# A change to a kernel

A Trainium2 kernel in raw Bass. Each change is traced through the code before it is run; then its result is given, and at the end why.

## The inputs

From the reference program:

~~~python
D_MODEL = 1024
BATCH = 1
SEQ = 256
DEPTH = 2
HEAD_DIM = 64
MOBA_HEADS = D_MODEL // (2 * HEAD_DIM)
MOBA_BLOCK = 256
MOBA_TOPK = 3
NSA_HEADS = D_MODEL // (2 * HEAD_DIM)
NSA_KV_GROUPS = 2
NSA_HEADS_PER_GROUP = NSA_HEADS // NSA_KV_GROUPS
NSA_CMP_BLOCK = 32
NSA_CMP_STRIDE = 16
NSA_CMP_HIDDEN = 256
NSA_SLC_BLOCK = 64
NSA_TOPN = 16
NSA_WINDOW = 512
NSA_FORCE_SCORE = 1e6
FOX_HEADS = D_MODEL // HEAD_DIM
D_FF = 4 * D_MODEL
REL_BUCKETS = 32
REL_MAX_DISTANCE = 1024
QUERY_BLOCK = 128
SEQ_ALIGN = MOBA_BLOCK
RMS_EPS = 1e-5
NEG_INF = -1e30
MOBA_W = MOBA_HEADS * HEAD_DIM
NSA_W = NSA_HEADS * HEAD_DIM
NSA_KV_W = NSA_KV_GROUPS * HEAD_DIM
EVEN_SPLITS = (MOBA_W, MOBA_W, MOBA_W, NSA_W) + (NSA_KV_W,) * 6 + (3 * NSA_HEADS,)
EVEN_IN = sum(EVEN_SPLITS)
FOX_W = FOX_HEADS * HEAD_DIM
ODD_SPLITS = (FOX_W, FOX_W, FOX_W, FOX_HEADS)
ODD_IN = sum(ODD_SPLITS)
N_BIAS_HEADS = MOBA_HEADS + NSA_HEADS
DEPTH_2 = 1
D_MIX = D_MODEL
D_POOL = D_MIX // 2
Q_BLOCK = 128
def setup_inputs(seed=0):
    out = dict(first_inputs(seed))
    for name, value in second_inputs(seed + 1).items():
        if name != "x":
            out[name + "_2"] = value
    return out
def setup_inputs(seed=0):
    import zlib
    import numpy as np
    out = dict(_drawn_inputs(seed))
    spreads = {}
    factors = {'mix_norm': 5.207,
     'cmp_pos_k': 8.0,
     'final_norm': 2.842,
     'b_ada_2': 2.908,
     'g_ffn1_2': 7.293,
     'g_mix_2': 4.866,
     'pool_scale_2': 6.509,
     'g_ffn2_2': 7.564}
    for name, (base, spread) in spreads.items():
        noise = np.random.default_rng([zlib.crc32(name.encode()), seed]).standard_normal(out[name].shape)
        drawn = base * np.exp(spread * noise) if base else spread * noise
        out[name] = jnp.asarray(drawn.astype(out[name].dtype))
    for name, factor in factors.items():
        out[name] = (out[name] * factor).astype(out[name].dtype)
    return out
~~~

## The kernel

This version passes the check below. Parts that the changes do not touch are left out, as marked.

~~~python
from contextlib import ExitStack
from functools import partial
import numpy as np
import concourse.bass as bass
from concourse import mybir
F32 = mybir.dt.float32
F32R = mybir.dt.float32r
ALU = mybir.AluOpType
ACT = mybir.ActivationFunctionType
AX_X = mybir.AxisListType.X
P = 128
T = 256
TT = T // P
D = 1024
KT = D // P
HD = 64
# ... lines 17 to 19 left out
RING = 4
FF1 = 4096 // T
FF2 = 2816 // T
# ... lines 23 to 37 left out
FIRST = {}
# ... lines 39 to 55 left out
N_HEADS = DIL[1]
CMP_COL = 2 * N_HEADS
class Tick:
    def __init__(self, tag, j, u, part, parts):
        self.tag, self.j, self.u, self.part, self.parts = tag, j, u, part, parts
# ... lines 61 to 63 left out
    def at(self, tag, j, part):
        return (self.tag, self.j, self.part) == (tag, j, part)
# ... lines 66 to 69 left out
    for tag, j, parts, length in units:
        for part in range(2 if tag.startswith("out") and j == 2 else parts):
# ... lines 72 to 91 left out
def close_tiles(ticks, first, tiles_before=0):
    for tick in ticks:
        tick.closed = [tiles_before + (i - first) // 2 for i in tick.pv if i >= first and i % 2 == 1]
    for tick, later, last in reversed(list(zip(ticks, ticks[1:], ticks[2:]))):
# ... lines 96 to 99 left out
GLU_ORDER = ([("A", 0), ("A", 1)] + [f for j in range(FF2 - 1) for f in (("G", j + 1), ("U", j + 1), ("D", j))] + [("D", FF2 - 1)])
# ... lines 101 to 103 left out
EVEN_UNITS = ([("v_even", j, 2, R_LEN) for j in (2, 3)] + [("kcvc", 0, 2, F_LEN), ("kskw", 0, 2, F_LEN), ("nq0", 0, 2, F_LEN),
              ("nq1", 0, 4, F_LEN), ("qm0", 0, 4, F_LEN), ("km0", 0, 4, F_LEN), ("km1", 0, 4, F_LEN), ("qm1", 0, 4, F_LEN)]
              + [("out_even", j, 4, R_LEN) for j in range(3)])
EVEN_TICKS = plan(EVEN_UNITS, spread(EVEN[0], [
    ("nq1", 0, 1), ("nq1", 0, 2), ("nq1", 0, 3), ("qm0", 0, 0), ("qm0", 0, 1), ("qm0", 0, 2), ("qm0", 0, 3),
    ("km0", 0, 0), ("km0", 0, 1), ("km0", 0, 2), ("km0", 0, 3), ("km1", 0, 0), ("km1", 0, 1), ("km1", 0, 2),
    ("km1", 0, 3), ("qm1", 0, 0), ("qm1", 0, 1), ("qm1", 0, 2), ("qm1", 0, 3), ("out_even", 0, 0),
    ("out_even", 0, 1), ("out_even", 0, 2), ("out_even", 0, 3), ("out_even", 1, 0)]))
NSA = 16
CMP_AT = [("nq1", 0, 0), ("nq1", 0, 0), ("qm0", 0, 1), ("qm0", 0, 1)]
CT_AT = [("km1", 0, 3), ("qm1", 0, 0), ("qm1", 0, 1), ("qm1", 0, 2)]
# ... lines 115 to 135 left out
def build(nc, stream, ada, cols, x, c_row, rel_table, rel_pick, dil_bias, pool_mat, b_forget, final_norm, g_final, out):
    ctx = ExitStack()
    with ctx:
        base = [-(-nc.sbuf_base // 64) * 64]
        def place(name, shape, dt=F32, at=None):
            size = -(-int(np.prod(shape[1:])) * 4 // 64) * 64
            if at is None:
# ... lines 143 to 145 left out
        def sem(name):
            return ctx.enter_context(nc.semaphore(name))
# ... lines 148 to 153 left out
        h = place("h", [P, TT, D])
# ... lines 155 to 160 left out
        TILE = 2 * T * 4
        hid_hi = place("hid_hi", [P, 3, 2 * T], F32R, at=q_at)
        hid_lo = place("hid_lo", [P, 3, 2 * T], F32R, at=q_at + 3 * TILE)
# ... lines 164 to 173 left out
        base[0] = V_at + 6 * D * 4
        tok = place("tok", [P, TT, D], at=V_at)
        ada_raw = place("ada_raw", [P, ADA_BUFS, D], at=V_at + 2 * D * 4)
        silu_row = place("silu_row", [P, D], at=V_at + (2 + ADA_BUFS) * D * 4)
        cmpw = place("cmpw", [P, 2, UNIT], at=V_at + 2 * D * 4)
# ... lines 179 to 181 left out
        cum_early = place("cum_early", [P, 16, P], at=V_at + 2 * D * 4)
        dil_b = place("dil_b", [P, HEADS, T], at=bias_at)
        row = place("row", [P, D], at=bias_at + 2 * D * 4)
        gate_row = place("gate_row", [P, D], at=bias_at + 3 * D * 4)
# ... lines 186 to 206 left out
        pc = place("pc", [P, 16, 16])
        low = place("low", [P, CMP_COL + 16])
        den = place("den", [P, CMP_COL + 16])
        wgt = place("wgt", [P, CMP_COL + 16])
# ... lines 211 to 235 left out
        ps = [ctx.enter_context(nc.psum_tensor(f"bank{i}", [P, 512], F32)) for i in range(8)]
        rel_dram = nc.dram_tensor("rel_scratch", (16, REL + 1), F32)
        cum_dram = nc.dram_tensor("cum_scratch", (16, T), F32)
        gate_dram = nc.dram_tensor("gate_scratch", (3, D), F32)
# ... lines 240 to 247 left out
        rel_landed = [sem("rel_landed0"), sem("rel_landed1")]
# ... lines 249 to 251 left out
        unit_used = sem("unit_used")
# ... lines 253 to 262 left out
        sums_done = sem("sums_done")
# ... lines 264 to 287 left out
        ck_done = sem("ck_done")
        kc_hi = sem("kc_hi")
        kc_ready = sem("kc_ready")
        cv_done = sem("cv_done")
        vcmp_ready = sem("vcmp_ready")
        crows = sem("crows")
        crows_sb = sem("crows_sb")
# ... lines 295 to 300 stand in the diff
        scores_done = sem("scores_done")
        logits_ready = sem("logits_ready")
        probs_ready = sem("probs_ready")
        weight_ready = sem("weight_ready")
        probs_scaled = sem("probs_scaled")
        probsT_done = sem("probsT_done")
        probsT_act = sem("probsT_act")
# ... lines 308 to 319 left out
        hid_ready = sem("hid_ready")
# ... lines 321 to 382 left out
        STACKS = {("kskw", 0): (5, True, 4), ("nq0", 0): (7, False, 4), ("nq1", 0): (5, False, 6),
                  ("qm0", 0): (4, False, 0), ("km0", 0): (5, True, 0), ("km1", 0): (4, True, 2), ("qm1", 0): (5, False, 2)}
# ... lines 385 to 389 left out
        NORMS = ["mix0", "mlp0", "mix1", "mlp1", "gf1", "gmix", "gf2", "last"]
# ... lines 391 to 399 left out
        def scaled_parts(name, t):
            if name == "mix0":
                return [("dve", 512), ("dve", D)]
            if t == 0 and name in SHIFTS:
                return [("dve", 512), ("act", 768), ("act", D)]
            if t == 1 and name != "last":
                return [("act", 256), ("act", 512), ("dve", D)]
            return [("act", 256), ("act", 512), ("act", D)]
        def scaled(name, t, c):
            ahead = [part for n in NORMS for k in range(TT) if (NORMS.index(n), k) < (NORMS.index(name), t) for part in scaled_parts(n, k)]
            parts = scaled_parts(name, t)
            last = next(i for i, (_, end) in enumerate(parts) if end > 256 * c)
            who = parts[last][0]
            return who, sum(w == who for w, _ in ahead + parts[:last + 1])
# ... lines 414 to 425 left out
        act_feat_before = {"mlp0": 0, "mlp1": FF1, "glu0": 2 * FF1, "glu1": 2 * FF1 + FF2}
        GLU_BEFORE = {"glu0": 0, "glu1": 2 * (FF2 - 1)}
        CROSS_BEFORE = {"mlp0": -4, "mlp1": 2 * FF1 - 8, "glu0": 4 * FF1 - 10, "glu1": 4 * FF1 + 2 * FF2 - 12}
        HALF_BEFORE = {"mlp0": 0, "mlp1": FF1 - 2, "glu0": 2 * FF1 - 4, "glu1": 2 * FF1 + 2 * FF2 - 6}
        BEGIN = {"mlp0": 0, "mlp1": 1, "glu0": 2, "glu1": 3}
        BEGIN_BANKS = (4, 7)
# ... lines 432 to 435 left out
        def ada_pieces(name, j):
            if name not in ADA_OF:
                return range(0)
            (first, last), j0, n = ADA_OF[name], *{"mlp0": (3, FF1 - 3), "mlp1": (3, FF1 - 5), "glu0": (1, FF2 - 3)}[name]
            if j < j0:
                return range(0)
            return range(first + (last - first) * min(j - j0, n) // n, first + (last - first) * min(j - j0 + 1, n) // n)
        block = ctx.enter_context(nc.Block())
        @block.sync
        def _(sp):
            sp.dma_start(h[:, 0, :], x[0:P, :]).then_inc(x_landed[0], 16)
            sp.dma_start(h[:, 1, :], x[P:T, :]).then_inc(x_landed[1], 16)
            for u in range(N_UNITS):
                if u >= RING:
                    sp.wait_ge(unit_used, u - RING + 1)
                for part in range(2):
                    part_ = slice(HALF * part, HALF * part + HALF)
# ... lines 453 to 462 left out
            for t in range(TT):
                for k in range(2):
                    quarter = slice(512 + 256 * k, 768 + 256 * k)
# ... lines 466 to 472 left out
        def _(pool):
# ... lines 474 to 478 left out
            def scale(first, last):
                for i in range(first, last):
                    pool.wait_ge(weight_ready, i + 1)
                    for t, lo, hi in ((1, 0, 256), (0, 256, 384)):
                        p_ = prob[:, i % 4, lo:hi]
                        gate = 1.0 if heads[i][5] is None else gates[:, t, heads[i][5]:heads[i][5] + 1]
                        ins = pool.tensor_scalar(p_, p_, wgt[:, 2 * i + t:2 * i + t + 1], gate, ALU.mult, ALU.mult)
                    ins.then_inc(probs_scaled, 1)
            def mask(c):
                pool.wait_ge(cum_landed[c], 16)
                four = slice(4 * c, 4 * c + 4)
                tri = pc_("tri", P).unsqueeze(1).to_broadcast([P, 4, P])
                pool.tensor_tensor(cum_early[:, four, :], cum_row[:, four, 0:P], tri, ALU.add).then_inc(masked, 1)
                pool.tensor_tensor(cum_row[:, four, P:T], cum_row[:, four, P:T], tri, ALU.add).then_inc(masked, 1)
            def modulation_weights(first, last):
                for p in range(first, last):
# ... lines 495 to 505 left out
            def store_gate(j):
                pool.wait_ge(gain_ready, j + 1)
                pool.dma_start(bass.AP(gate_dram, j * D, [[KT, P], [1, KT]]), gatec[:, KT * j:KT * j + KT]).then_inc(gate_stored, 16)
            def gate_rows(j):
                pool.wait_ge(gate_stored, 16 * j + 16)
                pool.dma_start(gate_row[:, :], bass.AP(gate_dram, j * D, [[0, P], [1, D]])).then_inc(gate_landed, 16)
# ... lines 512 to 518 left out
            zeros(slice(0, 6), 0)
# ... lines 520 to 528 left out
            zeros(slice(6, 8), 2)
# ... lines 530 to 581 left out
        def _(act):
            steps = [0]
            def chain(ins):
                steps[0] += 1
                ins.then_inc(act_step, 1)
                act.wait_ge(act_step, steps[0])
# ... lines 588 to 737 left out
            def mixer(kind, ticks, extras):
                prev = None
                for tick in ticks:
# ... lines 741 to 752 left out
                    for i in tick.s:
# ... lines 754 to 756 left out
                        for t, lo, hi in ((1, 0, 256), (0, 256, 384)):
                            kk = 2 * i + t
# ... lines 759 to 771 left out
            def begin(name, gated=False):
                u0 = FIRST[name]
                width = T if gated else 2 * T
# ... lines 775 to 793 left out
            def mlp(name):
                u0 = FIRST[name]
                begin(name)
                for n, (kind, j) in enumerate(MLP_ORDER[:-1]):
                    if kind == "R" and j + 2 < FF1:
                        j += 2
                        x = act_feat_before[name] + j
                        act.wait_ge(hid_ready, x * 3 + 2)
# ... lines 802 to 806 left out
                    if kind == "F":
                        x = act_feat_before[name] + j
                        if j > 2:
                            act.wait_ge(hid_ready, (x - 1) * 3 + 2)
# ... lines 811 to 863 left out
            def even_extras(tick):
# ... lines 865 to 888 left out
                if tick.at("km1", 0, 0):
                    act.wait_ge(cshifted, 1)
                    nc.scalar.activation(pc[:, :, 0:15], pc[:, :, 0:15], ACT.Exp, scale=-1.0).then_inc(cprobs, 1)
# ... lines 892 to 947 left out
            for t in range(TT):
                squares("last", t)
                act.wait_ge(gained, t + 1)
                act.wait_ge(inv_ready, NORM["last"] + t + 1)
# ... lines 952 to 959 left out
        def _(dve):
            steps = [0]
            def chain(ins):
                steps[0] += 1
                ins.then_inc(dve_step, 1)
                dve.wait_ge(dve_step, steps[0])
# ... lines 966 to 977 left out
            def add(name, sums, gate, t, k):
                if (t, k) == (1, 1):
                    dve.wait_ge(unit_used, FIRST[sums] + dict(PHASES)[sums])
                else:
                    dve.wait_ge(sums_done, SUMS[sums] + 2 * t + k + 1)
# ... lines 983 to 985 left out
                if gate is None:
                    nc.vector.tensor_tensor(to, ps[bank][:, :], to, ALU.add).then_inc(h_ready, 1)
                else:
                    chain(nc.vector.tensor_tensor(tok[:, t, half], ps[bank][:, :], gate[:, half], ALU.mult))
                    nc.vector.tensor_tensor(to, to, tok[:, t, half], ALU.add).then_inc(h_ready, 1)
            def first_mean(name, t):
                dve.wait_ge(sumsq, squares_before(name, t) + 1)
                nc.vector.tensor_scalar(stat[:, 2, t:t + 1], stat[:, 0, t:t + 1], EPS[name], None, ALU.add).then_inc(mean_ready, 1)
            def inverse_root(name, t, first_taken=False):
# ... lines 995 to 1004 left out
                nc.vector.scalar_tensor_tensor(out=stat[:, 7, t:t + 1], in0=b, scalar=1.5, in1=y, op0=ALU.add, op1=ALU.mult).then_inc(inv_ready, 1)
# ... lines 1006 to 1018 left out
            def two_means(t):
# ... lines 1020 to 1023 left out
                nc.vector.scalar_tensor_tensor(out=f[:, 4:5], in0=f[:, 5:6], scalar=EPS["gf1"], in1=f[:, 2:3],
                                               op0=ALU.mult, op1=ALU.add).then_inc(mean_ready, 1)
# ... lines 1026 to 1030 left out
            def both_norms_root(t):
# ... lines 1032 to 1037 left out
                nc.vector.scalar_tensor_tensor(out=f[:, 12:13], in0=f[:, 7:8], scalar=1.5, in1=f[:, 6:7],
                                               op0=ALU.add, op1=ALU.mult).then_inc(inv_ready, 1)
# ... lines 1040 to 1054 left out
            def turned(name, t, gain, shift=None, chunks=(0, 1, 2, 3), shifts=True):
                ts = slice(t * P, (t + 1) * P)
                for c in chunks:
# ... lines 1058 to 1061 left out
                    if shift is not None:
# ... lines 1063 to 1074 left out
            def gated_turn(name, sums, gain, shift, gate):
                for k in range(2):
                    add(name, sums, gate, 0, k)
# ... lines 1078 to 1080 left out
                add(name, sums, gate, 1, 0)
                turned(name, 0, gain, shift, (0,), False)
                add(name, sums, gate, 1, 1)
# ... lines 1084 to 1092 left out
            def fused_turn(name, sums, gain, shift):
                for k in range(2):
                    add(name, sums, None, 0, k)
# ... lines 1096 to 1101 left out
                add(name, sums, None, 1, 0)
                shift_chunk(name, 0, 1, gain, shift)
                turned(name, 0, gain, shift, (0,), False)
                add(name, sums, None, 1, 1)
# ... lines 1106 to 1115 left out
            def norm_turn(name, sums, gain):
                for k in range(2):
                    add(name, sums, None, 0, k)
                inverse_root(name, 0)
                rest_half()
                add(name, sums, None, 1, 0)
                turned(name, 0, gain, chunks=(0, 1))
                add(name, sums, None, 1, 1)
# ... lines 1124 to 1128 left out
            def stack(key, halves_=(0, 1)):
                bank, keys, tile = STACKS[key]
                for b in halves_:
                    dve.wait_ge(feat_hi, 2 * STACK_NO[key] + b + 1)
                    rows_ = slice(HD * b, HD * b + HD)
                    src = ps[bank][rows_, :].rearrange("p (a b) -> p a b", a=2)
                    hi = (k_two if keys else q_two)[rows_, tile:tile + 2, b, :]
                    dst = k_lo2[rows_, tile:tile + 2, b, :] if keys else q_two[HD * (1 - b):HD * (1 - b) + HD, tile:tile + 2, b, :]
                    ins = nc.vector.scalar_tensor_tensor(out=dst, in0=src, scalar=1.0 if keys else -0.125, in1=hi.bitcast(F32),
# ... lines 1138 to 1143 left out
            def mixer(kind, ticks, extras):
                prev = None
                for tick in ticks:
                    for i in tick.s:
# ... lines 1148 to 1151 left out
                        for t, lo, hi in ((1, 0, 256), (0, 256, 384)):
                            kk = 2 * i + t
                            ins = nc.vector.tensor_tensor_reduce(
                                logit[:, i % 2, lo:hi], ps[BANK_S][:, lo:hi], bias(t),
                                1.0, 4 * BIG, ALU.add, ALU.min, low[:, kk:kk + 1])
                        ins.then_inc(logits_ready, 1)
                    stacks = prev is not None and prev.part == prev.parts - 1 and (prev.tag, prev.j) in STACKS
# ... lines 1159 to 1170 left out
                    for i in tick.s:
                        dve.wait_ge(probs_ready, i + 1)
                        nc.vector.reciprocal(wgt[:, 2 * i:2 * i + 2], den[:, 2 * i:2 * i + 2]).then_inc(weight_ready, 1)
                    extras(tick)
                    if prev is not None:
# ... lines 1176 to 1181 left out
            def sums(to, slot, banks, taken, before, done):
                for nt, bank in enumerate(banks):
                    dve.wait_ge(taken, before + nt + 1)
                    nc.vector.tensor_tensor(to[:, nt * T:(nt + 1) * T], ps[bank][:, 0:T], cross[:, slot, nt, :], ALU.add).then_inc(done, 1)
            def hidden_part(x, slot):
                dve.wait_ge(hid_ready, x * 3 + 1)
                nc.vector.tensor_copy(hid_hi[:, slot, :], hid_f[:, :]).then_inc(hid_ready, 1)
                dve.wait_ge(hid_ready, x * 3 + 2)
                nc.vector.tensor_tensor(hid_lo[:, slot, :], hid_f[:, :], hid_hi[:, slot, :].bitcast(F32),
                                        ALU.subtract).then_inc(hid_ready, 1)
            def last_norm(t, k):
                half = slice(512 * k, 512 * k + 512)
                nc.vector.scalar_tensor_tensor(out=h[:, t, half], in0=h[:, t, half], scalar=fin[:, t, 13:14], in1=row[:, half],
                                               op0=ALU.mult, op1=ALU.mult).then_inc(h_final, 1)
            def gains(names):
                for name in names:
                    j = ("gf1", "gmix", "gf2").index(name)
                    g = gainc[:, KT * j:KT * j + KT]
                    cols_ = slice(3 * j * KT, 3 * j * KT + 3 * KT)
                    dve.wait_ge(ada_done, 3 * j * KT + 3 * KT)
                    chain(nc.vector.tensor_tensor(modc[:, cols_], modc[:, cols_], pc_("b_ada", 3 * KT, 3 * j * KT), ALU.add))
                    chain(nc.vector.tensor_scalar(g, modc[:, 3 * j * KT + KT:3 * j * KT + 2 * KT], 1.0, None, ALU.add))
                    if name == "gf1":
                        chain(nc.vector.tensor_tensor(g, g, pc_("final", KT), ALU.mult))
# ... lines 1206 to 1208 left out
            def modulation_column(p):
                dve.wait_ge(ada_landed[p % ADA_BUFS], 16 * (p // ADA_BUFS + 1))
                part = ada_raw[:, p % ADA_BUFS, :]
                nc.vector.tensor_tensor_reduce(part, part, silu_row[:, :], 1.0, 0.0, ALU.mult, ALU.add,
                                               modc[:, p:p + 1]).then_inc(ada_done, 1)
            def begin(name, gated=False):
                for t in range(TT):
                    dve.wait_ge(row_act, 2 * BEGIN[name] + t + 1)
                    rows_ = hid_act[:, 1 + t, 0:(T if gated else 2 * T)]
                    nc.vector.tensor_tensor(rows_, rows_, ps[BEGIN_BANKS[t]][:, T:2 * T] if gated else rows_, ALU.mult).then_inc(hid_rows, 1)
                    for half in range(((3, 1) if gated else (4, 0))[t]):
                        rest_half()
                for n, bank in enumerate(HIDDEN_BANKS[name]):
                    dve.wait_ge(act_feat, act_feat_before[name] + n + 1)
                    nc.vector.tensor_tensor(hid_lo[:, n, :], ps[bank][:, :], hid_hi[:, n, :].bitcast(F32), ALU.subtract).then_inc(hid_ready, 3)
            def mlp(name):
                u0, x0 = FIRST[name], act_feat_before[name]
                begin(name)
                for n, (kind, j) in enumerate(MLP_ORDER[:-1]):
                    if n >= 2:
                        advance(u0 + n + 3)
                    if kind == "F":
                        x = x0 + j
# ... lines 1232 to 1234 left out
                        sums(hid_act[:, j % 3, :], 0, MLP_BANKS[j % 2], crossed, CROSS_BEFORE[name] + 2 * j, hid_ready)
# ... lines 1236 to 1240 left out
                        nc.vector.tensor_tensor(hid_lo[:, j % 3, :], hid_f[:, :], hid_hi[:, j % 3, :].bitcast(F32),
                                                ALU.subtract).then_inc(hid_ready, 1)
                        if (name, j) == ("mlp1", FF1 - 2):
                            gains(("gf1", "gmix"))
            def glu(name):
                u0, x0 = FIRST[name], act_feat_before[name]
                begin(name, True)
                for n, (kind, j) in enumerate(GLU_ORDER[:-1]):
                    if n >= 2:
                        advance(u0 + n + 3)
                    if kind == "G":
                        sums(hid_act[:, j % 3, :], 0, GATE_BANKS, crossed, CROSS_BEFORE[name] + 2 * j, gate_summed)
                    if kind == "U":
                        x = x0 + j
                        dve.wait_ge(hid_ready, x * 3)
                        sums(hid_f[:, :], 1, UP_BANKS, up_crossed, GLU_BEFORE[name] + 2 * (j - 1), up_summed)
                        dve.wait_ge(up_summed, GLU_BEFORE[name] + 2 * j)
                        dve.wait_ge(act_feat, x + 1)
                        if j >= 3:
                            dve.wait_ge(unit_used, u0 + GLU_ORDER.index(("D", j - 3)) + 1)
                        nc.vector.tensor_tensor(hid_f[:, :], hid_act[:, j % 3, :], hid_f[:, :], ALU.mult).then_inc(hid_ready, 1)
# ... lines 1262 to 1264 left out
                        if (name, j) == ("glu0", FF2 - 2):
# ... lines 1266 to 1272 left out
            chain(nc.vector.memset(stat[:, 9, :], 1.0))
            dve.wait_ge(x_landed[0], 16)
            chain(nc.vector.tensor_tensor_reduce(tok[:, 0, 512:D], h[:, 0, 512:D], h[:, 0, 512:D], 1.0 / D, 0.0, ALU.mult, ALU.add,
# ... lines 1276 to 1296 left out
            def even_extras(tick):
                if tick.at("qm1", 0, 0):
                    dve.wait_ge(rel_landed[1], 16)
                if tick.at("kcvc", 0, 0):
                    values("even", (0,))
                    dve.wait_ge(gates_exp, 1)
                    chain(nc.vector.tensor_scalar(gates[:, :, :], gates_e[:, :, :], 1.0, None, ALU.add))
# ... lines 1304 to 1310 stand in the diff
                    chain(nc.vector.tensor_copy(pc[:, 8:16, 0:15], rel_late(31, 15)))
                if tick.at("kskw", 0, 1) or tick.at("nq0", 0, 0):
                    v = 0 if tick.tag == "kskw" else 1
                    pos = pc_("pos", 16, 16 * v)
                    if v == 0:
                        nc.vector.tensor_reduce(four_rows[:, :], ident.rearrange("p (g n) -> p n g", g=4), AX_X, ALU.add)
                        nc.vector.memset(blk[:, :, :, 30:32], 0.0)
                    dve.wait_ge(par_landed, 16)
                    if v == 0:
# ... lines 1320 to 1322 left out
                        chain(ins)
                    dve.wait_ge(pairs_taken, v + 1)
                    for g in range(2):
                        src = bass.AP(pair, v * 512 + g * T, [list(pair[:, v, g, 0:1].ap[0]), [2, 16], [16, 15]])
                        dst = blk[:, v, :, 15 * g:15 * g + 15]
                        ins = nc.vector.tensor_tensor(dst, src, pos.unsqueeze(2).to_broadcast([P, 16, 15]), ALU.add)
                    ins.then_inc(blocks_ready, 1)
                for v, where in enumerate((("qm0", 0, 1), ("km0", 0, 2))):
                    if tick.at(*where):
                        dve.wait_ge(hidden_exp, v + 1)
                        e = hidc_e[:, v, :, 0:30]
                        chain(nc.vector.tensor_scalar(e, e, 1.0, None, ALU.add))
                        chain(nc.vector.reciprocal(e, e))
# ... lines 1336 to 1341 left out
                if tick.at("km0", 0, 3):
                    dve.wait_ge(cscores, 1)
                    s4 = ps[2][:, :].rearrange("p (a c b) -> p a c b", a=16, c=2)
                    for part in range(2):
                        chain(nc.vector.tensor_tensor(pc[:, :, 0:15], s4[:, :, part, 0:15], pc[:, :, 0:15], ALU.add))
                    lo_ = low[:, CMP_COL:CMP_COL + 16]
                    chain(nc.vector.tensor_reduce(lo_, pc[:, :, 0:15], AX_X, ALU.min))
                    nc.vector.tensor_tensor(pc[:, :, 0:15], pc[:, :, 0:15], lo_.unsqueeze(2).to_broadcast([P, 16, 15]),
                                            ALU.subtract).then_inc(cshifted, 1)
# ... lines 1351 to 1357 stand in the diff
                    chain(nc.vector.tensor_tensor(w0, gates[:, :, :].rearrange("p t (h b) -> p t h b", b=3)[:, :, :, 0], w0, ALU.mult))
                    nc.vector.tensor_tensor(pc[:, :, 0:15], pc[:, :, 0:15], w_.unsqueeze(2).to_broadcast([P, 16, 15]),
                                            ALU.mult).then_inc(cscaled, 1)
            mixer("even", EVEN_TICKS, even_extras)
            norm_turn("mlp0", "out_even", pc_("mlp0", KT))
            mlp("mlp0")
            norm_turn("mix1", "mlp0", pc_("mix1", KT))
            chain(nc.vector.tensor_copy(wf_hi[:, :, :], wf))
            nc.vector.tensor_tensor(wf_lo[:, :, :], wf, wf_hi[:, :, :].bitcast(F32), ALU.subtract).then_inc(wf_ready, 1)
            advance(FIRST["v_fox"] + 4)
            def fox_extras(tick):
                if tick.at("v_fox", 2, 1):
                    dve.wait_ge(fz_done, 1)
                    dve.wait_ge(bfor_landed, 16)
                    chain(nc.vector.tensor_scalar(fz[:, 0, :], ps[7][0:16, 0:T], bfor[:, 0:1], None, ALU.add))
                    chain(nc.vector.tensor_scalar(fz[:, 1, :], fz[:, 0, :], -1.0, None, ALU.mult))
                    nc.vector.tensor_tensor(fz[:, 1, :], fz[:, 1, :], fz[:, 0, :], ALU.min).then_inc(fz_taken, 1)
                    dve.wait_ge(fz_exp, 1)
                    chain(nc.vector.tensor_scalar(fz[:, 0, :], fz[:, 0, :], 0.0, None, ALU.min))
                    chain(nc.vector.tensor_tensor(fz[:, 0, :], fz[:, 0, :], fz[:, 3, :], ALU.subtract))
                    chain(nc.vector.memset(fz[:, 1, :], 1.0))
                    nc.vector.tensor_tensor_scan(cum[:, :], fz[:, 1, :], fz[:, 0, :], 0.0, ALU.mult, ALU.add).then_inc(cum_ready, 1)
# ... lines 1380 to 1417 left out
            def gain_out(t):
                dve.wait_ge(h_ready, 4 * (NORMS.index("last") - 1) + 2 * t + 1)
                nc.vector.tensor_tensor(ada_raw[:, t, 0:512], h[:, t, 0:512], row[:, 0:512], ALU.mult).then_inc(gained, 1)
            def scale_out(t):
                for k in range(2):
                    quarter = slice(512 + 256 * k, 768 + 256 * k)
                    nc.vector.scalar_tensor_tensor(out=tok[:, t, quarter], in0=h[:, t, quarter], scalar=stat[:, 7, t:t + 1], in1=row[:, quarter],
                                                   op0=ALU.mult, op1=ALU.mult).then_inc(out_ready, 1)
            for t in range(TT):
                add("last", "glu1", gate_row, t, 0)
                add("last", "glu1", gate_row, t, 1)
                gain_out(t)
                inverse_root("last", t)
                dve.wait_ge(inv_ready, NORM["last"] + t + 1)
                scale_out(t)
        @block.tensor
        def _(pe):
            def three(dst, l_hi, l_lo, r_hi, r_lo, start, stop):
                nc.tensor.matmul(dst, l_hi, r_lo, start=start, stop=False)
                nc.tensor.matmul(dst, l_lo, r_hi, start=False, stop=False)
                return nc.tensor.matmul(dst, l_hi, r_hi, start=False, stop=stop)
            def wait_weights(u, part):
                pe.wait_ge(lo_ready, 2 * u + part + 1)
            def feature_part(u, bank, part, parts):
                wh = w_hi[:, u % RING, :].rearrange("p (k c) -> p k c", k=KT)
                wl = w_lo[:, u % RING, :].rearrange("p (k c) -> p k c", k=KT)
                n = KT // max(parts, 2)
                for first in range(KT * part // parts, KT * (part + 1) // parts, n):
                    if first % 4 == 0:
                        wait_weights(u, first // 4)
                    for nt in range(2):
                        for k in range(first, first + n):
                            cols_ = slice(nt * P, nt * P + P)
                            ins = three(ps[bank][:, nt * T:(nt + 1) * T], wh[:, k, cols_], wl[:, k, cols_],
# ... lines 1452 to 1454 left out
            def wide_part(u, bank, nt):
                wh = w_hi[:, u % RING, :].rearrange("p (k c) -> p k c", k=KT)
                wl = w_lo[:, u % RING, :].rearrange("p (k c) -> p k c", k=KT)
                cols_ = slice(nt * P, nt * P + P)
                for half in range(2):
                    if nt == 0:
                        pe.wait_ge(hi_ready, 2 * u + half + 1)
                    for k in range(4 * half, 4 * half + 4):
                        nc.tensor.matmul(ps[bank][:, 0:2 * T], wh[:, k, cols_], a_two[:, :, k, :], start=k == 0, stop=False)
                for half in range(2):
                    if nt == 0:
                        wait_weights(u, half)
                    for k in range(4 * half, 4 * half + 4):
                        ins = nc.tensor.matmul(ps[bank][:, T:2 * T], wl[:, k, cols_], a_hi[:, k, :], start=False, stop=k == KT - 1)
                ins.then_inc(unit_used if nt else half_done, 1)
            def wide_unit(u, banks):
                for nt in range(2):
                    wide_part(u, banks[nt], nt)
            def first_rows(name, u, j, t, half, terms="hrl"):
                wh = w_hi[:, (u + j) % RING, :].rearrange("p (k c) -> p k c", k=4)
                wl = w_lo[:, (u + j) % RING, :].rearrange("p (k c) -> p k c", k=4)
                ts = slice(t * P, (t + 1) * P)
                dst = ps[BEGIN_BANKS[t]][:, :]
                if "h" in terms:
# ... lines 1479 to 1481 left out
                    for k in (2 * half, 2 * half + 1):
                        nc.tensor.matmul(dst, a_hi[:, 4 * j + k, ts], wh[:, k, :], start=j == 0 and k == 0, stop=False)
# ... lines 1484 to 1487 left out
                for k in (2 * half, 2 * half + 1):
                    nc.tensor.matmul(dst, a_hi[:, 4 * j + k, ts], wl[:, k, :], start=False, stop=False)
                pe.wait_ge(act_split, TURN[name] + 4 * t + 2 * j + half + 1)
                for k in (2 * half, 2 * half + 1):
                    ins = nc.tensor.matmul(dst, a_lo[:, 4 * j + k, ts], wh[:, k, :], start=False, stop=j == 1 and k == 3)
                if half == 1 and t == 1:
                    ins.then_inc(unit_used, 1)
                elif (half, j) == (1, 1):
                    ins.then_inc(rows_done, 1)
            def turn_hidden(name, t):
                pe.wait_ge(hid_rows, 2 * BEGIN[name] + t + 1)
                for n, bank in enumerate(HIDDEN_BANKS[name]):
                    for nt in range(2):
# ... lines 1501 to 1507 stand in the diff
                if by_rows:
                    order = [(k, t, n) for t, n in four for k in range(2)]
                else:
                    order = [(k, t, n) for k in range(2) for t, n in four]
                if part == 0:
                    wait_weights(u, 0)
# ... lines 1514 to 1521 stand in the diff
                        ins.then_inc(sums_done, 1)
                if part == parts - 1:
                    ins.then_inc(unit_used, 1)
            def turn_rows(name, t):
                for c in range(4):
                    who, parts = scaled(name, t, c)
# ... lines 1528 to 1538 left out
            def end_rows(name, parts):
                parts(0, 2)
                if name == "last":
# ... lines 1542 to 1551 left out
                if name != "last":
# ... lines 1553 to 1569 left out
            def opening(name, phase, j, t, k, terms="hrl", width=D):
                u = FIRST[phase] + j
                wh = w_hi[:, u % RING, 0:2 * width].rearrange("p (k c) -> p k c", k=2)
                wl = w_lo[:, u % RING, 0:2 * width].rearrange("p (k c) -> p k c", k=2)
                ts = slice(t * P, (t + 1) * P)
                for term in terms:
# ... lines 1576 to 1585 left out
                    rows_, weights = (a_lo if term == "l" else a_hi), (wl if term == "r" else wh)
                    for n in range(2):
                        w = min(512, width - 512 * n)
                        ins = nc.tensor.matmul(ps[BANK_A[2 * t + n]][:, 0:w], rows_[:, 2 * j + k, ts], weights[:, k, 512 * n:512 * n + w],
# ... lines 1590 to 1658 left out
            OUT_TILE = {"even": (4, 6, 0, 2), "fox": (0, 2, 4, 6), "dil": (4, 6, 0, 2)}
            def out_part(kind, j, part, parts=4):
                u = FIRST["out_" + kind] + j
                m = OUT_TILE[kind][j]
                if part == 0 and kind == "dil" and j < 2:
                    pe.wait_ge(y_split, 2 if j == 0 else j + 1)
                elif part == 0:
# ... lines 1666 to 1675 stand in the diff
                row_part(FIRST[phase] + j, BANK_A, lambda k: a_hi[:, 2 * j + k, :], lambda k: a_lo[:, 2 * j + k, :], width, False, j == 3,
                         part, parts)
            def stacked_feature(tick):
                n = STACK_NO[(tick.tag, tick.j)]
                if tick.part == 0 and n >= 2:
                    pe.wait_ge(feat_taken, 2 * (n - 1))
                feature_part(tick.u, STACKS[(tick.tag, tick.j)][0], tick.part, tick.parts)
# ... lines 1683 to 1697 left out
            first_value = partial(opening, "mix0", "v_even", width=V1W)
# ... lines 1699 to 1723 left out
            def compress(v, half):
                if v == 1:
                    pe.wait_ge(feat_taken, 2 * STACK_NO[("nq0", 0)] + 2)
# ... lines 1727 to 1734 left out
            def even_extras(tick):
# ... lines 1736 to 1767 left out
                if tick.at("km1", 0, 2):
# ... lines 1769 to 1774 left out
                for c, where in enumerate(CT_AT):
                    if tick.at(*where):
# ... lines 1777 to 1781 left out
                        for k in range(4):
                            hh, t = 2 * c + k // 2, k % 2
                            ins = nc.tensor.transpose(ps[(2, 7, 2, 7)[c]][0:15, k * P:(k + 1) * P], pc[:, 8 * t + hh, 0:15], ident)
# ... lines 1785 to 1802 left out
            def mlp(name, then):
                u0, x0 = FIRST[name], act_feat_before[name]
                def rows_(j, part, parts, by_rows=False):
                    if part == 0:
                        pe.wait_ge(hid_ready, (x0 + j) * 3 + 3)
                    row_part(u0 + MLP_ORDER.index(("R", j)), BANK_A, lambda k: hid_hi[:, j % 3, k * T:(k + 1) * T],
                             lambda k: hid_lo[:, j % 3, k * T:(k + 1) * T], D, j == 0, j == FF1 - 1, part, parts, by_rows, sums=j == FF1 - 1)
                begin_hidden(name, name)
                turn_hidden(name, 0)
                for n, (kind, j) in enumerate(MLP_ORDER):
# ... lines 1813 to 1815 left out
                        wide_part(u0 + n, MLP_BANKS[0][1], 1)
                    elif kind == "F":
                        pe.wait_ge(hid_ready, (x0 + j - 2) * 3 + (3 if j == 3 else 2))
                        wide_unit(u0 + n, MLP_BANKS[j % 2])
                    if kind == "R" and j < FF1 - 2:
                        rows_(j, 0, 1)
                end_stage(then, lambda n, part, parts=4: rows_(FF1 - 2 + n, part, parts, True))
# ... lines 1823 to 1832 stand in the diff
                    if (kind, j) == ("G", 1):
                        wide_part(u0 + n, GATE_BANKS[0], 0)
                        turn_hidden(name, 1)
                        wide_part(u0 + n, GATE_BANKS[1], 1)
                    elif kind == "G":
                        pe.wait_ge(gate_summed, GLU_BEFORE[name] + 2 * (j - 1))
                        wide_unit(u0 + n, GATE_BANKS)
# ... lines 1840 to 1843 left out
                    if kind == "D" and j < FF2 - 2:
                        rows_(j, 0, 1)
                end_stage(then, lambda n, part, parts=4: rows_(FF2 - 2 + n, part, parts, True))
# ... lines 1847 to 1900 left out
            glu("glu1", "last")
# ... lines 1902 to 1931 left out
def lay_out(a):
# ... lines 1933 to 1935 left out
    def rows(w):
        n, width = w.shape[0] // T, w.shape[1]
        u = w.reshape(n, 2, P, width).transpose(0, 2, 1, 3).reshape(n, P, 2 * width)
        if 2 * width < UNIT:
            u = np.concatenate([u, np.zeros((n, P, UNIT - 2 * width), u.dtype)], axis=2)
# ... lines 1941 to 1948 left out
    nq = w[:, 1536:2048].reshape(D, 2, 4, HD).transpose(0, 2, 1, 3).reshape(D, 512)
    c = {n: w[:, 2048 + 128 * i:2176 + 128 * i] for i, n in enumerate(("kc", "vc", "ks", "vs", "kw", "vw"))}
    parts = [rows(np.concatenate([w[:, 1024:1536], c["vs"], c["vw"], w[:, 2816:2840]], axis=1))]
# ... lines 1952 to 1960 left out
    parts += in_order(GLU_ORDER, A=firsts(np.concatenate([a["w1_gate_2"][0][:, 0:T], a["w1_up_2"][0][:, 0:T]], axis=1)),
                      G=feats(a["w1_gate_2"][0]), U=feats(a["w1_up_2"][0]), D=rows(a["w1_down_2"][0]))
# ... lines 1963 to 1965 left out
    parts += in_order(GLU_ORDER, A=firsts(np.concatenate([a["w2_gate_2"][0][:, 0:T], a["w2_up_2"][0][:, 0:T]], axis=1)),
                      G=feats(a["w2_gate_2"][0]), U=feats(a["w2_up_2"][0]), D=rows(a["w2_down_2"][0]))
# ... lines 1968 to 1972 left out
    for n, (w, b) in enumerate(zip(a["w_ada_2"][0].T.reshape(9, D, D), a["b_ada_2"][0].reshape(9, D))):
        gate = n % 3 == 2
        ada.append(w.reshape(P, KT, D).transpose(1, 0, 2) if gate else w.reshape(KT, P, D))
# ... lines 1976 to 1979 left out
        np.eye(P, dtype=np.float32), col(a["mix_norm"][0]), col(a["mlp_norm"][0]), col(a["mix_norm"][1]), col(a["mlp_norm"][1]),
# ... lines 1981 to 1990 left out
def kernel(**inputs):
# ... lines 1992 to 1996 left out
    out = nc.dram_tensor("out", (T, D), F32, kind="ExternalOutput").ap()
    build(nc, out=out, **args)
    r = run_bass_kernel_spmd(nc, [{"in_" + k: v for k, v in arrays.items()}], core_ids=[0])
    return r.results[0]["out"].reshape(1, T, D)
~~~

## The check

Each version is built for the chip and then run in the instruction-level simulator with its race detector on. The run must end, and the outputs must be finite and agree with the reference within bounds. A version can fail by a data race, a semaphore race, a deadlock, NaN or inf, wrong values, a read of memory that it has not written, or a refusal by the build. The simulator fills memory that was never written with NaN and refuses most reads of bytes that still belong to an earlier tile. The race detector takes semaphore waits and drains, with what follows from them, as order. Queue order serves between TensorE's matmuls and transposes, except in the row-tile case below; on another engine it does not order a compute instruction's write after an earlier compute instruction's read, whatever the distance. It also counts as data races, when nothing orders them, two engines on one PSUM bank and 32-partition quadrant, reads included; two matmuls from different row tiles of one tiling mode into one bank and quadrant; and two Pool instructions in which different Q7 cores both read or both write the same 16 partitions, the cores being counted from each operand's start partition. A wait on an engine's compute instruction covers its earlier compute instructions. Most reads of SBUF or PSUM bytes last written under another tensor's name are refused, padding included.

## Change 1, to the kernel above

~~~diff
--- before.py
+++ after.py
@@ -295,6 +295,7 @@
         cscores = sem("cscores")
         cshifted = sem("cshifted")
         cprobs = sem("cprobs")
+        csummed = sem("csummed")
         cscaled = sem("cscaled")
         cprobsT = sem("cprobsT")
         cprobsT_sb = sem("cprobsT_sb")
@@ -1304,7 +1305,7 @@
                     chain(nc.vector.reciprocal(gates[:, :, :], gates[:, :, :]))
                 if tick.at("kcvc", 0, 1):
                     values("even", (2,))
-                if tick.at("nq0", 0, 1):
+                if tick.at("nq1", 0, 1):
                     dve.wait_ge(rel_landed[0], 16)
                     nc.vector.memset(pc[:, 0:8, 7:15], BIG)
                     nc.vector.tensor_copy(pc[:, 0:8, 0:7], rel_late(159, 7))
@@ -1351,7 +1352,10 @@
                 if tick.at("km1", 0, 1):
                     dve.wait_ge(cprobs, 1)
                     d_, w_ = den[:, CMP_COL:CMP_COL + 16], wgt[:, CMP_COL:CMP_COL + 16]
-                    chain(nc.vector.tensor_reduce(d_, pc[:, :, 0:15], AX_X, ALU.add))
+                    nc.vector.tensor_reduce(d_, pc[:, :, 0:15], AX_X, ALU.add).then_inc(csummed, 1)
+                if tick.at("km1", 0, 2):
+                    d_, w_ = den[:, CMP_COL:CMP_COL + 16], wgt[:, CMP_COL:CMP_COL + 16]
+                    dve.wait_ge(csummed, 1)
                     w0 = w_.rearrange("p (t h) -> p t h", t=2)
                     d0 = d_.rearrange("p (t h) -> p t h", t=2)
                     chain(nc.vector.reciprocal(w0, d0))
@@ -1501,7 +1505,8 @@
                         f = 2 * n + nt
                         ins = nc.tensor.transpose(ps[bank][:, nt * T + t * P:nt * T + t * P + P], hid_act[:, 1 + t, f * P:(f + 1) * P], ident)
                 ins.then_inc(hid_turned, 1)
-            def row_part(u, banks, l_hi, l_lo, width, start, stop, part, parts, by_rows=False, sums=False):
+            def row_part(u, banks, l_hi, l_lo, width, start, stop, part, parts, by_rows=False, sums=False,
+                         last_bank=None, low_ready=None):
                 wh = w_hi[:, u % RING, 0:2 * width].rearrange("p (k c) -> p k c", k=2)
                 wl = w_lo[:, u % RING, 0:2 * width].rearrange("p (k c) -> p k c", k=2)
                 four = [(t, n) for t in range(TT) for n in range(2)]
@@ -1514,8 +1519,21 @@
                 for k, t, n in order[8 * part // parts:8 * (part + 1) // parts]:
                     if (k, t, n) == (1, 0, 0):
                         wait_weights(u, 1)
+                    if last_bank is not None and (k, t, n) == (0, 1, 1):
+                        last_bank()
                     w = min(512, width - 512 * n)
                     sl = slice(512 * n, 512 * n + w)
+                    if low_ready is not None and (t, n) == (0, 0):
+                        dst, rows_ = ps[banks[0]][:, 0:w], slice(0, P)
+                        nc.tensor.matmul(dst, l_hi(k)[:, rows_], wl[:, k, sl], start=start and k == 0, stop=False)
+                        nc.tensor.matmul(dst, l_hi(k)[:, rows_], wh[:, k, sl], start=False, stop=False)
+                        if k == 1:
+                            low_ready()
+                            for kk in range(2):
+                                ins = nc.tensor.matmul(dst, l_lo(kk)[:, rows_], wh[:, kk, sl], start=False, stop=stop and kk == 1)
+                            if sums:
+                                ins.then_inc(sums_done, 1)
+                        continue
                     ins = three(ps[banks[2 * t + n]][:, 0:w], l_hi(k)[:, t * P:(t + 1) * P], l_lo(k)[:, t * P:(t + 1) * P],
                                 wh[:, k, sl], wl[:, k, sl], start and k == 0, stop and k == 1)
                     if sums and k == 1 and (t, n) != (1, 1):
@@ -1666,10 +1684,10 @@
                     pe.wait_ge(tile_split, TILES_BEFORE[kind] + 2 * ((j - 2 if kind == "dil" else j) + 1))
                 if part == 0 and j == 0:
                     pe.wait_ge(feat_taken, 2 * {"even": 6, "fox": 14, "dil": 18}[kind])
-                if part == 1 and j == 0:
+                def last_bank():
                     pe.wait_ge(feat_taken, 2 * {"even": 7, "fox": 15, "dil": 19}[kind])
                 row_part(u, BANK_B, lambda k: q_two[:, m + k, 0, :], lambda k: q_two[:, m + k, 1, :], D, j == 0, j == 3,
-                         part, parts, by_rows=j >= 2, sums=j == 3)
+                         part, parts, by_rows=j >= 2, sums=j == 3, last_bank=last_bank if j == 0 else None)
             def value_part(name, phase, j, part, parts, width=D):
                 if part == 0:
                     pe.wait_ge(act_split, split_no(name, 1, j))
@@ -1823,10 +1841,14 @@
             def glu(name, then):
                 u0, x0 = FIRST[name], act_feat_before[name]
                 def rows_(j, part, parts, by_rows=False):
+                    last = j == FF2 - 1
+                    def low_ready():
+                        pe.wait_ge(hid_ready, (x0 + j) * 3 + 3)
                     if part == 0:
-                        pe.wait_ge(hid_ready, (x0 + j) * 3 + 3)
+                        pe.wait_ge(hid_ready, (x0 + j) * 3 + (2 if last else 3))
                     row_part(u0 + GLU_ORDER.index(("D", j)), BANK_A, lambda k: hid_hi[:, j % 3, k * T:(k + 1) * T],
-                             lambda k: hid_lo[:, j % 3, k * T:(k + 1) * T], D, j == 0, j == FF2 - 1, part, parts, by_rows, sums=j == FF2 - 1)
+                             lambda k: hid_lo[:, j % 3, k * T:(k + 1) * T], D, j == 0, last, part, parts, by_rows, sums=last,
+                             low_ready=low_ready if last and part == 0 else None)
                 begin_hidden("gf1" if name == "glu0" else "gf2", name)
                 turn_hidden(name, 0)
                 for n, (kind, j) in enumerate(GLU_ORDER):
~~~

### Trace

1. The hunks, in order.
- A new semaphore `csummed` is added.
- The DVE preset of `pc`, with its `dve.wait_ge(rel_landed[0], 16)`, moves from tick ("nq0",0,1) to ("nq1",0,1).
- The compressed softmax sum stays at ("km1",0,1) and increments `csummed`. Reciprocal, gate product and the `cscaled` increment move to ("km1",0,2).
- `row_part` gains `last_bank` and `low_ready`.
- `out_part` moves its second `feat_taken` wait from the start of part 1 to group (0,1,1).
- `glu`'s last D unit starts on `hid_ready` +2 and takes +3 before the low terms.

2. `csummed`. There is one increment, on the `tensor_reduce`, and one wait, `dve.wait_ge(csummed, 1)`, at the next tick. `chain` counts at build time through `steps[0]`, so one chained instruction fewer shifts both sides equally. `d_` and `w_` are redefined in the new block, so the names exist. Reciprocal reads `den[:, CMP_COL:CMP_COL+16]` after the wait. The head reciprocals between them write columns `2*i:2*i+2`, at most 2*N_HEADS-1, which is below CMP_COL. The later write of `pc` follows a completed read of it. This part is ordered.

3. Does the later `cscaled` block PE? The transposes of `pc` sit at `CT_AT`, starting at ("km1",0,3), one tick after the new place. The PE lines for ("km1",0,2) are left out, so no cycle can be shown there.

4. `low_ready` arithmetic, j = FF2-1 = 10, slot 10 % 3 = 1. With `by_rows` the order is (k,t,n) = (0,0,0), (1,0,0), (0,0,1), (1,0,1), and so on. With four parts, part 0 holds the first two entries.
- k=0 issues hi·wl and hi·wh.
- k=1 takes `wait_weights(u, 1)`, issues the same pair, calls `low_ready`, then adds lo(0)·wh(0) and lo(1)·wh(1).
That is all six products once, with stop on kk=1 and one `sums_done` increment, as `three` would give. `start` is False because j is not 0. The bank is `banks[0]` and the columns 0:128, matching t=0, n=0.

5. Is hi complete at +2? The product increments `hid_ready` to x*3+1. `hidden_part` then waits for +1, copies `hid_hi` (+2), waits and writes `hid_lo` (+3). The call itself lies in left-out lines, but that count fits its printed body. Later groups in the unit read lo after `low_ready` has been issued on the same PE queue. This closes on what is printed.

6. `last_bank` for out j=0, not by rows: indices 0..3 are (0,0,0), (0,0,1), (0,1,0), (0,1,1). Four parts of two groups put indices 2 and 3 in part 1. The wait now stands before index 3, so index 2 runs with only the first `feat_taken` wait (12 for even). The stack it guards is ("qm1",0) in bank 5. Whether bank 5 is the third or fourth entry of `BANK_B` is left out. No failure is shown, and the operands are `q_two` tiles 4 and 5, guarded by `tile_split`, not tile 2 where qm1 goes.

7. The moved preset: are the written bytes safe? `pc` is placed on its own and is next used by DVE at ("km0",0,3), long after ("nq1",0,1). The memset and the two copies write disjoint regions, and the last is chained. The destination is fine.

8. What else did the moved wait cover? `rel_landed[0]` marks a DMA of relative-bias rows. The DVE mixer runs, per tick, first `for i in tick.s:` with `nc.vector.tensor_tensor_reduce(logit[...], ps[BANK_S][:, lo:hi], bias(t), ...)`, and only after that `extras(tick)`. A wait inside extras therefore protects head logits from the next tick onward.

9. Which head runs first? The `spread` list begins with ("nq1",0,1) and holds 24 places: three in nq1, four in qm0, four in km0, four in km1, four in qm1, four in out_even 0 and one in out_even 1. Head 0 is at ("nq1",0,1). Heads 0..14 reach ("km1",0,3), head 15 is at ("qm1",0,0), and head 16 is at ("qm1",0,1).

10. Are these score places, and do the bias waits live in extras? `NSA = 16` makes heads 0..15 the NSA passes. The first head of the other kind is 16, at ("qm1",0,1). The bare `dve.wait_ge(rel_landed[1], 16)` stands in extras at ("qm1",0,0), exactly one tick before it and with no use of its own there. This shows the pattern: the bias of the second group is ordered by an extras wait one tick ahead. The counterpart for the first group was `rel_landed[0]` at ("nq0",0,1), before any head.

11. The new walk on DVE: at ("nq0",0,1) no `rel_landed[0]` wait; at ("nq1",0,0) none; at ("nq1",0,1), head 0 reads `bias(1)` over columns 0:256 and `bias(0)` over 256:384, then extras wait for 16. The read of head 0 precedes the wait meant to cover it. Head 1 at ("nq1",0,2) is after it.

12. Could another wait stand in? `scores_done` comes from PE matmuls on q and k, which do not read relative-bias rows. `par_landed` belongs to another load, issued by SP, and gives no order for this one: the Trainium skill's DMA page says completion is not FIFO per issuing engine and that only the full count of 16 means all data landed. Four lines at the head of the score loop (1148 to 1151) are left out and could hold a wait, but the separate `rel_landed[1]` wait in extras argues against one there.

13. Is the landing time a defence? The DMA may well have finished by then, in which case the values are right, but nothing orders its SBUF write against the DVE read. A detector that takes only semaphore waits and drains as order reports it even if the DMA has finished by then.

14. Weighing. The softmax split and the GLU low terms balance. The `BANK_B` order is unverified and would also give a race if wrong. The strongest finding is head 0's unguarded read of the bias rows against their DMA. The forecast is a data race between that DMA write and the DVE logits instruction at ("nq1",0,1).

Verdict before the run: it fails with a data race (chance of passing: 14 in 100).

### Result

The version failed with a data race.

~~~text
RaceCondition: Single-core race (core 0)
READ(rel_band_74) without proper synchronization with prior op WRITE(rel_band_74) that updates rel_landed0 to 16, but this READ only waited on rel_landed0 >= 0. The prior op is SDMA packets on SWDGE queue 0 (qPoolDynamic) engines 0,1,2,3,4,5,6,7,8,9,10,11,12,13,14,15 (#4 on engine 0).
Prior Instruction I-668 :  PL DMACopy wait:S[unit_used]>=3 out=[dt.float32@rel_band_74_set+2048:[[4096, 128], [256, 8], [1, 256]]] in=[dt.float32@rel_scratch_set+4096:[[1, 128], [512, 8], [1, 256]]] queue=qPoolDynamic mode=Copy oob_is_err=True cce_op=AluOpType.bypass single_packet=False ant_dge_precooked=False  update:S[rel_landed0]+=16
Current Instruction I-3255 : DVE TENSOR_TENSOR_REDUCE_ADD_MIN wait:S[scores_done]>=1 out=[dt.float32@logit_80_set:[[768, 128], [1, 256]], dt.float32@low_101_set+1:[[112, 128], [1, 1]]] in=[dt.float32@bank6_set:[[512, 128], [1, 256]], dt.float32@rel_band_74_set+2303:[[4096, 128], [-1, 256]], 4000000000000000000000000000000, 1] isa_opcode=174 verify=True op_name=TENSOR_TENSOR_REDUCE_ADD_MIN rd1_en=True subdim=0 shape=CustomDveShape.TTSS imm2=0.0 row=2 perf_max=0 stateful=False 
~~~

## Trying a fix

Step 11 found this fault: I-3255 is its head 0 read, of `rel_band_74`; I-668 is the DMA counted by `rel_landed0`, needed at 16, waited at 0. The repair must wait before that read; ("nq1",0,0) mirrors `rel_landed[1]` and lets the preset stay moved.

~~~diff
--- before.py
+++ after.py
@@ -1306,6 +1306,7 @@
                 if tick.at("kcvc", 0, 1):
                     values("even", (2,))
+                if tick.at("nq1", 0, 0):
+                    dve.wait_ge(rel_landed[0], 16)
                 if tick.at("nq1", 0, 1):
-                    dve.wait_ge(rel_landed[0], 16)
                     nc.vector.memset(pc[:, 0:8, 7:15], BIG)
                     nc.vector.tensor_copy(pc[:, 0:8, 0:7], rel_late(159, 7))
~~~

The extras of ("nq1",0,0) precede the score loop of ("nq1",0,1) on DVE, so the full count of 16 now orders the band DMA before head 0 and, later, the preset. No count changes, and the wait still stands later than in the passing kernel. The remaining risk is a fault the race hid: the `last_bank` wait leans on the left-out `BANK_B` order. The softmax split and the low terms balance, so passing is likely. Chance of passing: 85 in 100.

The patched version passed the check.

The run confirms that a full-count wait at ("nq1", 0, 0) orders the band DMA before head 0 and the `rel_late` copies; the patched version was not run on a chip. The patch cures the fault with no extra wait, and the preset keeps its new place. It gives up only the wait's move past ("nq1", 0, 0). The other hunks passed together, so none is proven alone.

## Why change 1 failed

The deciding rule is that on a DMA's semaphore only the full count of 16 shows that all its data landed, as the Trainium skill's DMA page says, and here DVE had no wait that covers the band DMA before head 0's read. Before the change, the wait in extras at ("nq0", 0, 1) stood ahead of every head.

A chip lacks the order too, so head 0 could read stale bias. The DMA may still land in time, but nothing guarantees it; change 1 was not run on a chip.

The trace in hindsight. The forecast was right, and by the true cause. Steps 8, 9 and 11 decided it, and they hold. The message names no tick, but with the passing run it places head 0's read after the extras of ("nq1", 0, 0) and before the wait at ("nq1", 0, 1). That agrees with the mapping of `spread` places to heads that step 9 assumed. The message also shows that the left-out score lines hold no covering wait, which step 12 inferred. Step 6 left the entry of bank 5 in `BANK_B` open, and steps 3 and 5 rested partly on left-out lines. The patched version keeps the softmax split, the `last_bank` wait and the early start of the last D unit, so the check finds no fault in them.

To carry over. When a semaphore wait moves along with the code beside it, list every later use of the data the wait covers, on that engine and on engines ordered through it, and check that each one, unlike head 0's bias read ahead of `extras(tick)`, still has this wait or another that covers it ahead of it.
